# A change to a kernel

A Trainium2 kernel in Tile. Each change is traced through the code before it is run; then its result is given, and at the end why.

## The inputs

From the reference program:

~~~python
D_MODEL = 2048
BATCH = 1
SEQ = 256
DEPTH = 2
A_HEADS = 8
A_HEAD_DIM = 128
A_ROT_DIM = A_HEAD_DIM // 4
IDX_HEADS = 16
IDX_DIM = 64
IDX_ROT_DIM = IDX_DIM // 4
TOPK_MAX = 256
MLA_HEADS = 8
MLA_NOPE = 128
MLA_ROPE = 64
MLA_V = 128
Q_LORA = 512
KV_LORA = 256
FFN_DIM = -(-8 * D_MODEL // (3 * 256)) * 256
ROPE_THETA = 500000.0
MLA_ROPE_THETA = 10000.0
ALPHA = (2 * DEPTH) ** 0.25
BETA = (8 * DEPTH) ** -0.25
LN_EPS = 1e-5
RMS_EPS = 1e-6
Q_BLOCK = 128
SPARSE_Q_BLOCK = 64
A_WIDTH = A_HEADS * A_HEAD_DIM
IN_SIZES = (A_WIDTH, A_WIDTH, A_WIDTH, IDX_HEADS * IDX_DIM, IDX_HEADS, IDX_DIM, Q_LORA, KV_LORA, MLA_ROPE)
IN_COLS = sum(IN_SIZES)
kernel_name = "hybrid_dsa_mla_deepnorm_block"
_drawn_inputs = setup_inputs
def setup_inputs(seed: int = 0) -> dict:
    key = jax.random.key(seed)
    ks = jax.random.split(key, 16)
    f32 = jnp.float32
    nrm = lambda k, shape, scale: jax.random.normal(k, shape, f32) * scale
    mix_width = A_WIDTH + MLA_HEADS * MLA_V
    return {
        "x": jax.random.normal(ks[0], (BATCH, SEQ, D_MODEL), f32),
        "positions": jnp.broadcast_to(jnp.arange(SEQ, dtype=jnp.int32), (BATCH, SEQ)),
        "w_in": nrm(ks[1], (DEPTH, D_MODEL, IN_COLS), D_MODEL ** -0.5),
        "g_cq": 1.0 + nrm(ks[2], (DEPTH, Q_LORA), 0.02),
        "g_ckv": 1.0 + nrm(ks[3], (DEPTH, KV_LORA), 0.02),
        "w_uq": nrm(ks[4], (DEPTH, Q_LORA, MLA_HEADS * (MLA_NOPE + MLA_ROPE)), Q_LORA ** -0.5),
        "w_ukv": nrm(ks[5], (DEPTH, KV_LORA, MLA_HEADS * (MLA_NOPE + MLA_V)), KV_LORA ** -0.5),
        "w_o": nrm(ks[6], (DEPTH, mix_width, D_MODEL), BETA * mix_width ** -0.5),
        "ln1_g": 1.0 + nrm(ks[7], (DEPTH, D_MODEL), 0.02),
        "ln1_b": nrm(ks[8], (DEPTH, D_MODEL), 0.02),
        "w_gate": nrm(ks[9], (DEPTH, D_MODEL, FFN_DIM), D_MODEL ** -0.5),
        "w_up": nrm(ks[10], (DEPTH, D_MODEL, FFN_DIM), D_MODEL ** -0.5),
        "w_down": nrm(ks[11], (DEPTH, FFN_DIM, D_MODEL), BETA * FFN_DIM ** -0.5),
        "ln2_g": 1.0 + nrm(ks[12], (DEPTH, D_MODEL), 0.02),
        "ln2_b": nrm(ks[13], (DEPTH, D_MODEL), 0.02),
    }
def setup_inputs(seed=0):
    import zlib
    import numpy as np
    out = dict(_drawn_inputs(seed))
    spreads = {}
    factors = {'g_cq': 8.0, 'g_ckv': 8.0}
    for name, (base, spread) in spreads.items():
        noise = np.random.default_rng([zlib.crc32(name.encode()), seed]).standard_normal(out[name].shape)
        drawn = base * np.exp(spread * noise) if base else spread * noise
        out[name] = __import__('jax').numpy.asarray(drawn.astype(out[name].dtype))
    for name, factor in factors.items():
        out[name] = (out[name] * factor).astype(out[name].dtype)
    return out
~~~

## The kernel

This version passes the check below. Parts that the changes do not touch are left out, as marked.

~~~python
import math
from contextlib import ExitStack
import numpy as np
import concourse.bass as bass
import concourse.tile as tile
from concourse import mybir
from concourse._compat import with_exitstack
from concourse.masks import make_identity
F32 = mybir.dt.float32
F32R = mybir.dt.float32r
I32 = mybir.dt.int32
AF = mybir.ActivationFunctionType
ALU = mybir.AluOpType
AX = mybir.AxisListType
PSUM = bass.MemoryType.PSUM
P = 128
D = 2048
S = 256
NT = S // P
DEPTH = 2
A_HEADS, A_DIM, A_ROT = 8, 128, 32
I_HEADS, I_DIM, I_ROT = 16, 64, 16
M_HEADS, M_NOPE, M_ROPE, M_V = 8, 128, 64, 128
QL, KVL = 512, 256
FFN = 5632
TOPK = min(256, S // 4)
THETA, M_THETA = 500000.0, 10000.0
ALPHA = (2 * DEPTH) ** 0.25
LN_EPS, RMS_EPS = 1e-5, 1e-6
A_SCALE = A_DIM ** -0.5
M_SCALE = (M_NOPE + M_ROPE) ** -0.5
IW_SCALE = I_HEADS ** -0.5 * I_DIM ** -0.5
BIG = 1e38
MASKED = -3.0e38
TAKEN = -3.4e38
KU = 2
C = 512
NKT = D // P
NFC = FFN // C
RAW = 4
UNITS, MORE = 5, 2
RAWMORE, RAWSUM = 3, 2
HALF = NKT // KU // 2
SOONER = 60
SOON = 200
FIRSTD = 3
T2, T2MORE = 4, 7
QI0, TA, QI1, TB, KA0, QA0, VA0, KA1, QA1, VA1 = range(10)
IN_BLOCKS = [(3072, 512), (4096, 512), (3584, 512), (4608, 400), (1024, 512), (0, 512),
             (2048, 512), (1536, 512), (512, 512), (2560, 512)]
def _freqs():
    def f(theta, rot):
        half = rot // 2
        e = np.float32(-2.0) * np.arange(half, dtype=np.float32) / np.float32(rot)
        return [float(v) for v in np.float32(theta) ** e]
    return f(THETA, A_ROT) + f(M_THETA, M_ROPE)
@with_exitstack
def hybrid_trunk(ctx: ExitStack, tc: tile.TileContext, x, xt_in, pos, w_in, g_cq, g_ckv, w_uq,
                 w_ukv, w_o, ln1_g, ln1_b, ln1_T, w_gu, w_down, ln2_g, ln2_b, ln2_T, out):
    nc = tc.nc
    const = ctx.enter_context(tc.tile_pool(name="const", bufs=1))
    sb = ctx.enter_context(tc.tile_pool(name="sb", bufs=1))
    ps = ctx.enter_context(tc.tile_pool(name="ps", bufs=1, space=PSUM))
    uid = [0]
    def nm(s):
        uid[0] += 1
        return f"{s}{uid[0]}"
    def t8(shape, dt, s):
        return sb.tile(shape, dt, name=nm(s), tag="a8", bufs=10)
    phase = {"name": None, "pool": None, "cm": None, "n": 0}
    def turn(name):
        if phase["cm"] is not None:
            phase["cm"].__exit__(None, None, None)
        phase["cm"] = None
        if name is not None:
            phase["cm"] = tc.tile_pool(name=nm(name), bufs=1)
            phase["pool"] = phase["cm"].__enter__()
        phase["name"] = name
    def pt(shape, dt, s, tag=None, bufs=1):
        assert phase["name"] == "att"
        return phase["pool"].tile(shape, dt, name=nm(s), tag=tag or s, bufs=bufs)
    def t4(shape, dt, s):
        return pt(shape, dt, s, "a4", 8)
    def t2(shape, s, dt=F32):
        if phase["name"] == "att":
            phase["t2"] = phase.get("t2", 0) + 1
            if phase["t2"] * T2MORE % (T2 + T2MORE) < T2MORE:
                return pt(shape, dt, s, "t2", T2MORE)
        return sb.tile(shape, dt, name=nm(s), tag="t2", bufs=T2)
    def small(shape, s, bufs=4):
        return sb.tile(shape, F32, name=nm(s), tag=s, bufs=bufs)
    turns = {}
    def bank(i, s):
        return ps.tile([P, C], F32, name=nm(s), tag=f"b{i}", bufs=1)
    def in_turn(s, first, n):
        turns[s] = turns.get(s, -1) + 1
        return bank(first + turns[s] % n, s)
    def acc():
        return in_turn("acc", 0, 4)
    def trp():
        return in_turn("tr", 4, 2)
    def att():
        return ps.tile([P, 2, C], F32, name=nm("att"), tag="b67", bufs=1)
    mm = nc.tensor.matmul
    def f(ap):
        return ap.bitcast(F32)
    xt = [t8([P, D], F32, "x") for _ in range(NT)]
    xh = [t8([P, NKT, P], F32R, "xh") for _ in range(NT)]
    xl = [t8([P, NKT, P], F32R, "xl") for _ in range(NT)]
    def load_xT(u):
        ks = slice(KU * u, KU * u + KU)
        s = t2([P, NT, KU, P], "xs")
        nc.sync.dma_start(s, xt_in[u])
        for t in range(NT):
            split(xh[t][:, ks, :], xl[t][:, ks, :], s[:, t])
    def load_x():
        for t in range(NT):
            nc.sync.dma_start(xt[t], x[t * P:(t + 1) * P, :])
    ident = const.tile([P, P], F32, name="ident")
    masks = {}
    mhalf = const.tile([P, 1], F32, name="mhalf")
    make_identity(nc, ident)
    def make_masks():
        cmask, selmask = (pt([P, S], F32, s) for s in ("cmask", "selmask"))
        masks.update(c=cmask, sel=selmask)
        nc.gpsimd.memset(cmask, 0.0)
        nc.gpsimd.affine_select(out=cmask[:, P:], in_=cmask[:, P:], compare_op=ALU.is_ge, fill=MASKED,
                                base=0, pattern=[[-1, P]], channel_multiplier=1)
        nc.vector.tensor_scalar(selmask, cmask, 1.0 / 3.0, -BIG, ALU.mult, ALU.add)
    def causal(m, t):
        return m if t else m[:, P:]
    freqs = _freqs()
    NF = len(freqs)
    cosA = const.tile([P, NT, 16], F32, name="cosA")
    cosM = const.tile([P, NT, 32], F32, name="cosM")
    sinA = const.tile([P, NT, 2, 16], F32, name="sinA")
    sinM = const.tile([P, NT, 2, 32], F32, name="sinM")
    def rope_tables():
        work = t2([P, 9, NF], "rope")
        invf = work[:, 8, :]
        for i, v in enumerate(freqs):
            nc.gpsimd.memset(invf[:, i:i + 1], v)
        pos_i = const.tile([P, NT], I32, name="pos_i")
        with nc.allow_non_contiguous_dma(reason="one position per partition"):
            nc.gpsimd.dma_start(pos_i, pos.rearrange("o (t p) -> p (o t)", p=P))
        pos_f = const.tile([P, NT], F32, name="pos_f")
        nc.vector.tensor_copy(pos_f, pos_i)
        a, ab = work[:, 0:2, :], work[:, 6:8, :]
        for t in range(NT):
            nc.vector.tensor_scalar(a[:, t, :], invf, pos_f[:, t:t + 1], None, ALU.mult)
        af = a.rearrange("p t f -> p (t f)")
        k, kh = (work[:, i:i + 2, :].rearrange("p t f -> p (t f)") for i in (2, 4))
# ... lines 153 to 161 left out
        def rounded(dst, src, scale):
            nc.vector.tensor_scalar(dst, src, scale, magic, ALU.mult, ALU.add)
            nc.vector.tensor_scalar(dst, dst, magic, None, ALU.subtract)
        def take(m):
            for c in parts:
                nc.vector.scalar_tensor_tensor(af, m, -c, af, op0=ALU.mult, op1=ALU.add)
        rounded(k, af, 1.0 / two_pi)
        rounded(kh, k, 2.0 ** -11)
        nc.vector.tensor_scalar(kh, kh, 2.0 ** 11, None, ALU.mult)
        nc.vector.tensor_tensor(k, k, kh, op=ALU.subtract)
        for c in parts:
            for m in (kh, k):
                nc.vector.scalar_tensor_tensor(af, m, -c, af, op0=ALU.mult, op1=ALU.add)
        rounded(k, af, 1.0 / two_pi)
        take(k)
        pi = float(np.nextafter(np.float32(math.pi), np.float32(0)))
        nc.vector.tensor_scalar(af, af, pi, -pi, ALU.min, ALU.max)
        hp = const.tile([P, 1], F32, name="hp")
        nc.vector.memset(hp, math.pi / 2)
        nc.vector.scalar_tensor_tensor(ab.rearrange("p t f -> p (t f)"), af, -1.0, af, op0=ALU.mult, op1=ALU.max)
        for c, s, lo, hi in ((cosA, sinA, 0, 16), (cosM, sinM, 16, 48)):
            nc.scalar.activation(c, ab[:, :, lo:hi], AF.Sin, bias=hp, scale=-1.0)
            nc.scalar.activation(s[:, :, 1, :], a[:, :, lo:hi], AF.Sin)
            nc.vector.tensor_scalar(s[:, :, 0, :], s[:, :, 1, :], -1.0, None, ALU.mult)
    def rope(dst, src, nh, hd, rot, cos, sin):
        half = rot // 2
        s3 = src.rearrange("p (h d) -> p h d", d=hd)
        d3 = dst.rearrange("p (h d) -> p h d", d=hd)
        a = t2([P, nh, 2, half], "ra")
# ... lines 191 to 199 left out
    def step(task):
        try:
            task[0] = units_gone[0] + (next(task[1]) or 1)
        except StopIteration:
            tasks.remove(task)
    def tick():
        units_gone[0] += 1
        for task in list(tasks):
            if task in tasks and task[0] <= units_gone[0]:
                step(task)
    def spawn(gen):
        task = [0, gen]
        tasks.append(task)
        step(task)
        return task
    def behind(*before):
        while any(b in tasks for b in before):
            yield 1
    def finish(*ends):
        while any(e in tasks for e in ends):
            for task in list(tasks):
                if any(e in tasks for e in ends):
                    step(task)
    def some(key, have, more):
        if phase["name"] == "more":
            phase[key] = phase.get(key, 0) + 1
            if phase[key] * more % (have + more) < more:
                return phase["pool"], more
        return sb, have
    def load_raw(src, n):
        pool, bufs = some("raw", RAW, RAWMORE)
        raw = pool.tile([P, KU * C], F32, name=nm("raw"), tag="raw", bufs=bufs)
        nc.sync.dma_start(raw[:, :n], src)
        return raw
    def load_sum(a, b):
        raw = phase["pool"].tile([P, KU * C], F32, name=nm("sum"), tag="sum", bufs=RAWSUM)
        nc.sync.dma_start(raw, a)
        nc.gpsimd.dma_start(raw, b, accum_op=ALU.add)
        return raw
    def parts(raw, n, own=None):
        if own is not None:
            wh, wl = own[:, 0], own[:, 1]
        else:
            pool, bufs = some("n", UNITS, MORE)
            wh = pool.tile([P, KU * C], F32R, name=nm("wh"), tag="wh", bufs=bufs)
            wl = pool.tile([P, KU * C], F32R, name=nm("wl"), tag="wl", bufs=bufs)
        nc.scalar.activation(wh[:, :n], raw[:, :n], AF.Copy)
        nc.vector.tensor_tensor(wl[:, :n], raw[:, :n], f(wh[:, :n]), op=ALU.subtract)
        return wh[:, :n].rearrange("p (k c) -> p k c", k=KU), wl[:, :n].rearrange("p (k c) -> p k c", k=KU)
    def load_unit(src, n):
        return parts(load_raw(src, n), n)
    def proj(units, lhs, n, before=None, split_t=None, banks=None):
        o = [bank(i, "acc") for i in banks] if banks else [acc() for _ in range(NT)]
        loaded = []
        last = len(units) - 1
        def go(t, u):
            (wh, wl), ks = loaded[u], units[u][1]
            for j, k in enumerate(ks):
                h, l = lhs(t, k)
                a, b = wh[:, j, :n], wl[:, j, :n]
                first, final = u == 0 and j == 0, u == last and j == len(ks) - 1
                mm(o[t][:, :n], h, a, start=first, stop=False)
                mm(o[t][:, :n], h, b, start=False, stop=False)
                mm(o[t][:, :n], l, a, start=False, stop=final)
        for u, (src, ks) in enumerate(units):
            if before is not None:
                before(u)
            loaded.append(load_unit(src, src.shape[-1]))
            for t in range(1 if split_t else NT):
                go(t, u)
            tick()
        if split_t:
            split_t()
            for u in range(len(units)):
                go(1, u)
                tick()
        return o
    def transpose4(srcs, psum):
        for i, s in enumerate(srcs):
            nc.tensor.transpose(psum[:, i * P:(i + 1) * P], s, ident)
    def split(hi, lo, src):
        nc.scalar.activation(hi, src, AF.Copy)
        nc.vector.tensor_tensor(lo, src, f(hi), op=ALU.subtract)
    def xlhs(xh, xl):
        return lambda t, k: (xh[t][:, k, :], xl[t][:, k, :])
    def moments(y):
        st = small([P, D // C, 6], "bnst")
        for c in range(D // C):
            nc.vector.bn_stats(st[:, c, :], y[:, c * C:(c + 1) * C])
        mv = small([P, 2], "bnmv")
        nc.vector.bn_aggr(mv, st.rearrange("p c s -> p (c s)"))
        rs = small([P, 1], "bnrs")
        ve = small([P, 1], "bnve")
        nc.vector.tensor_scalar(ve, mv[:, 1:2], LN_EPS, None, ALU.add)
        nc.gpsimd.tensor_tensor(rs, ve, mhalf, op=ALU.pow)
        return mv[:, 0:1], rs
    def normalise(y, m):
        mu, rs = m
        for c in range(D // C):
            sl = slice(c * C, (c + 1) * C)
            nc.vector.tensor_scalar(y[:, sl], y[:, sl], mu, rs, ALU.subtract, ALU.mult)
            yield c, sl
    def norm_T(gbT, y, hi, lo, wait):
        for _ in normalise(y, moments(y)):
            pass
        yield wait
        pair = att()
        for c in range(D // C):
# ... lines 308 to 317 left out
    def load_gbT(src):
        gbT = sb.tile([P, 2, NKT], F32, name=nm("gbT"), tag="gbT", bufs=2)
        nc.gpsimd.dma_start(gbT, src)
        return gbT
    def load_gb(g, b, sl):
        gc, bc = t2([P, C], "g"), t2([P, C], "b")
        nc.gpsimd.dma_start(gc, g[sl].partition_broadcast(P))
        nc.gpsimd.dma_start(bc, b[sl].partition_broadcast(P))
        return gc, bc
    def affine(g, b, c, by=None):
        sl = slice(c * C, (c + 1) * C)
        gc, bc = load_gb(g, b, sl)
        for v in (gc, bc) if by else ():
            nc.scalar.activation(v, v, AF.Copy, scale=by)
        for t in range(NT):
            nc.vector.tensor_tensor(xt[t][:, sl], xt[t][:, sl], gc, op=ALU.mult)
            nc.vector.tensor_tensor(xt[t][:, sl], xt[t][:, sl], bc, op=ALU.add)
    def gains():
        g, b, b2 = (t8([P, D], F32, s) for s in ("gall", "ball", "ball"))
        for d, v in ((g, ln2_g), (b, ln2_b), (b2, ln2_b)):
            nc.gpsimd.dma_start(d, v[DEPTH - 1].partition_broadcast(P))
        return g, b, b2
# ... lines 340 to 344 left out
        def store(v, c0, n, queue=nc.sync):
            queue.dma_start(out[t * P:(t + 1) * P, c0:c0 + n], v)
# ... lines 347 to 370 left out
    def softmax_head(lg, t, n):
        mx = small([P, 1], "mx")
        nc.vector.tensor_reduce(mx, lg, axis=AX.X, op=ALU.max, negate=True)
        sm = small([P, 1], "sm")
        nc.scalar.activation(lg, lg, AF.Exp, bias=mx, accum_out=sm)
        rc = small([P, 1], "rc")
        nc.vector.reciprocal(rc, sm)
        nc.vector.tensor_scalar(lg, lg, rc, None, ALU.mult)
    def attend(logits_of, scale, bias, v_of, oh, ol, h0):
        lgs = []
        lp = att()
        logits_of(h0, [[lp[:, j, 0:P], lp[:, j, P:3 * P]] for j in range(2)])
        for t in range(NT):
            n = P * (t + 1)
            lg = t2([P, 2, n], "lg")
            nc.vector.scalar_tensor_tensor(lg, lp[:, :, t * P:t * P + n], scale,
                                           bias[t].unsqueeze(1).to_broadcast([P, 2, n]), op0=ALU.mult, op1=ALU.add)
            for j in range(2):
                softmax_head(lg[:, j, :], t, n)
            lgs.append(lg)
        yield 3
        prs = []
        for j in range(2):
            tp = trp()
            transpose4([lgs[0][:, j, :], lgs[1][:, j, 0:P], lgs[1][:, j, P:]], tp)
            pr = t2([P, 3 * P], "pr")
            nc.scalar.activation(pr, tp[:, :3 * P], AF.Copy)
            prs.append(pr)
        yield 1
        op = trp()
        for j, pr in enumerate(prs):
            v0, v1 = v_of(h0 + j)
            ov = op[:, j * S:(j + 1) * S]
            mm(ov, v0, pr[:, 0:S], start=True, stop=False)
            mm(ov[:, P:], v1, pr[:, S:], start=False, stop=True)
        split(oh.rearrange("p j t -> p (j t)"), ol.rearrange("p j t -> p (j t)"), op)
    def layer(l, xh, xl, norms, last):
        xk = xlhs(xh, xl)
        def in_chunk(b, before=None, split_t=None):
            n = IN_BLOCKS[b][1]
            return proj([(w_in[b][l, u], range(u * KU, (u + 1) * KU)) for u in range(NKT // KU)], xk, n,
                        before, split_t)
        def transpose_out(s, dst):
            tp = trp()
            transpose4([s[:, j * P:(j + 1) * P] for j in range(4)], tp)
            nc.scalar.activation(dst, tp.rearrange("p (k t) -> p k t", k=4), AF.Copy)
# ... lines 417 to 429 left out
        def dup_rope(src, cos, sin, rot):
            s = t2([P, 2, 64], "dup")
            nc.scalar.activation(s[:, 0, :], src, AF.Copy)
            rope(s[:, 0, :], src, 1, 64, rot, cos, sin)
            nc.vector.tensor_copy(s[:, 1, :], s[:, 0, :])
            return s
        def dup_T(s, tp):
            transpose4([s.rearrange("p a b -> p (a b)")], tp)
        def dup_out(dst, t, tp):
            nc.scalar.activation(dst[:, t * P:(t + 1) * P], tp[:, :P], AF.Copy)
# ... lines 440 to 450 left out
        def rms(src, n, g):
            y = t2([P, n], "rn")
            ss = small([P, 1], "ss")
            nc.scalar.activation(y, src, AF.Square, accum_out=ss)
            ve = small([P, 1], "rve")
            nc.gpsimd.tensor_scalar(ve, ss, 1.0 / n, RMS_EPS, ALU.mult, ALU.add)
            rs = small([P, 1], "rrs")
            nc.gpsimd.tensor_tensor(rs, ve, mhalf, op=ALU.pow)
            nc.vector.scalar_tensor_tensor(y, src, rs, g, op0=ALU.mult, op1=ALU.mult)
            return y
        def rms_T(y, n, tp):
            transpose4([y[:, i * P:(i + 1) * P] for i in range(n // P)], tp)
        def rms_out(n, dst, t, tp):
            tv = tp[:, :n].rearrange("p (k t) -> p k t", t=P)
            with tc.high_priority(offset=SOON):
                split(dst[:, 0, :, t * P:(t + 1) * P], dst[:, 1, :, t * P:(t + 1) * P], tv)
        def tb_post(o):
            gq = t2([P, QL], "gq")
            gk = t2([P, KVL], "gk")
            nc.gpsimd.dma_start(gq, g_cq[l].partition_broadcast(P))
            nc.gpsimd.dma_start(gk, g_ckv[l].partition_broadcast(P))
            ckv = t2([P, NT, KVL], "ckv")
            sd = []
            for t in range(NT):
                nc.scalar.activation(cq[t][:, 432:512], o[t][:, 0:80], AF.Copy)
                nc.scalar.activation(ckv[:, t, :], o[t][:, 80:336], AF.Copy)
                sd.append(dup_rope(o[t][:, 336:400], cosM[:, t], sinM[:, t], M_ROPE))
            ys = [(rms(ckv[:, t, :], KVL, gk), rms(cq[t], QL, gq)) for t in range(NT)]
            yield 3
            for t, (yk, yq) in enumerate(ys):
                if t:
                    yield 2
                tp, tq = trp(), trp()
                rms_T(yk, KVL, tp[:, P:])
                dup_T(sd[t], tp)
                rms_T(yq, QL, tq)
                rms_out(KVL, ckvT, t, tp[:, P:])
                dup_out(kpT, t, tp)
                rms_out(QL, cqT, t, tq)
        def indexer():
            yield from behind(p_ta, p_qi0, p_qi1)
            score = [pt([P, P * (t + 1)], F32, f"score{t}") for t in range(NT)]
            for t in range(NT):
                n = P * (t + 1)
                per = C // n
                for h0 in range(0, I_HEADS, 2 * per):
# ... lines 497 to 508 left out
                    for j in range(per):
                        for r in range(2):
                            h = h0 + 2 * j + r
                            nc.vector.scalar_tensor_tensor(
                                score[t], rl[r][:, j, :], wi[t][:, h:h + 1],
                                causal(masks["c"], t) if h == 0 else score[t], op0=ALU.mult, op1=ALU.add)
                    yield 2
            for t in range(NT):
                for _ in range(TOPK // 8):
                    m8 = small([P, 8], "m8")
                    nc.vector.max(m8, score[t])
                    nc.vector.match_replace(score[t], m8, score[t], TAKEN)
                    yield 1
                nc.vector.tensor_scalar(bias[t], score[t], (MASKED + TAKEN) / 2, BIG, ALU.is_le, ALU.mult)
                nc.vector.tensor_tensor(bias[t], bias[t], causal(masks["sel"], t), op=ALU.add)
        def cqk(t, k):
            return cqT[:, 0, k, t * P:(t + 1) * P], cqT[:, 1, k, t * P:(t + 1) * P]
        def ckk(t, k):
            return ckvT[:, 0, k, t * P:(t + 1) * P], ckvT[:, 1, k, t * P:(t + 1) * P]
        def nope_T(dst, blocks, nk, rhs):
            us = [load_unit(b, KU * C) for b in blocks]
            for hp in range(2):
                o = acc()
                for j in range(2):
                    h = 2 * hp + j
                    ov = o[:, j * S:(j + 1) * S]
                    for k in range(nk):
                        wh, wl = (m[:, k % KU, h * P:(h + 1) * P] for m in us[k // KU])
                        mm(ov, wh, rhs[:, 0, k, :], start=k == 0, stop=False)
                        mm(ov, wh, rhs[:, 1, k, :], start=False, stop=False)
                        mm(ov, wl, rhs[:, 0, k, :], start=False, stop=k == nk - 1)
                nc.scalar.activation(dst[:, 2 * hp:2 * hp + 2, :].rearrange("p j t -> p (j t)"), o, AF.Copy)
                if hp or nk > KU:
                    tick()
        oT = {}
        def mla_half(hf):
            qn = t4([P, 4, S], F32, "qn")
            kn = t4([P, 4, S], F32, "kn")
            vb = t4([P, NT, C], F32, "vb")
            nope_T(qn, [w_uq[hf][l, u] for u in range(2)], QL // P, cqT)
            nope_T(kn, [w_ukv[hf][l, 0]], KVL // P, ckvT)
            o = proj([(w_ukv[2 + hf][l, 0], range(2))], ckk, C)
            for t in range(NT):
                nc.scalar.activation(vb[:, t, :], o[t], AF.Copy)
            return qn, kn, vb
        def mla_attend(hp, m, wait, *before):
            yield wait
            yield from behind(*before)
            qn, kn, vb = m
            if "B" not in oT:
                oT["B"] = [t8([P, M_HEADS, S], F32R, "oB") for _ in range(2)]
            def logits(h0, dst):
                ts = [slice(t * P, (t + 1) * P) for t in range(NT)]
                for j in range(2):
                    for t in range(NT):
                        h = (h0 + j) % 4
                        mm(dst[j][t], qn[:, h, ts[t]], kn[:, h, :P * (t + 1)], start=t == 0, stop=False)
                for t in range(NT):
                    for j in range(2):
                        pr = slice(64 * j, 64 * j + 64)
                        mm(dst[j][t], qpT[pr, h0 // 2, ts[t]], kpT[pr, :P * (t + 1)], start=False, stop=t == NT - 1)
            h0 = 2 * hp
            yield from attend(logits, M_SCALE, [causal(masks["c"], t) for t in range(NT)],
                              lambda h: (vb[:, 0, (h % 4) * P:(h % 4 + 1) * P], vb[:, 1, (h % 4) * P:(h % 4 + 1) * P]),
                              oT["B"][0][:, h0:h0 + 2, :], oT["B"][1][:, h0:h0 + 2, :], h0)
        def dsa_qk(b):
            dst = t4([P, 4, S], F32, "qk")
            o = in_chunk(b)
            return dst, spawn(heads_T(o, 4, A_DIM, A_ROT, [cosA[:, t] for t in range(NT)],
                                      [sinA[:, t] for t in range(NT)], dst))
        def dsa_v(b):
            va = t4([P, NT, C], F32, "va")
            o = in_chunk(b)
            for t in range(NT):
                nc.scalar.activation(va[:, t, :], o[t], AF.Copy)
            return va
        def dsa_attend(hp, kaT, qaT, va, wait, *before):
            yield wait
            yield from behind(*before)
            if "A" not in oT:
                oT["A"] = [t8([P, A_HEADS, S], F32R, "oA") for _ in range(2)]
            def logits(h0, dst):
                for j in range(2):
                    for t in range(NT):
                        h = (h0 + j) % 4
                        mm(dst[j][t], qaT[:, h, t * P:(t + 1) * P], kaT[:, h, :P * (t + 1)], start=t == 0,
                           stop=t == NT - 1)
            h0 = 2 * hp
            yield from attend(logits, A_SCALE, bias,
                              lambda h: (va[:, 0, (h % 4) * P:(h % 4 + 1) * P], va[:, 1, (h % 4) * P:(h % 4 + 1) * P]),
                              oT["A"][0][:, h0:h0 + 2, :], oT["A"][1][:, h0:h0 + 2, :], h0)
        def aff(c):
            if l:
                affine(ln2_g[l - 1], ln2_b[l - 1], c)
        qi_whole = t8([P, I_HEADS // 2, S], F32, "qiT")
        qiT = [qi_whole[:, 0:4, :], qi_whole[:, 4:8, :]]
        if l == 0:
            turn("att")
            o = in_chunk(QI0, load_xT)
            nc.gpsimd.memset(mhalf, -0.5)
            make_masks()
            rope_tables()
        else:
            o = in_chunk(QI0, None, lambda: finish(*norms))
            turn("att")
            make_masks()
        p_qi0 = spawn(heads_T(o, 8, I_DIM, I_ROT, cosI, sinI, qiT[0]))
        kiT, kpT = pt([P, S], F32, "kiT"), pt([P, S], F32, "kpT")
        wi = [pt([P, I_HEADS], F32, "wi", bufs=2) for _ in range(NT)]
        cq = [pt([P, QL], F32, "cq", bufs=2) for _ in range(NT)]
        cqT = t8([P, 2, QL // P, S], F32R, "cqT")
        ckvT = t4([P, 2, KVL // P, S], F32R, "ckvT")
        qpT = t4([P, M_HEADS // 2, S], F32, "qpT")
        bias = [pt([P, P * (t + 1)], F32, f"selb{t}") for t in range(NT)]
        o = in_chunk(TA)
        p_ta = spawn(ta_post(o))
        o = in_chunk(QI1)
        p_qi1 = spawn(heads_T(o, 8, I_DIM, I_ROT, cosI, sinI, qiT[1]))
        p_ix = spawn(indexer())
        o = in_chunk(TB)
        p_tb = spawn(tb_post(o))
        if l == 0:
            load_x()
        ka, p_ka = dsa_qk(KA0)
        finish(p_tb)
        o = proj([(w_uq[2][l, u], range(u * KU, (u + 1) * KU)) for u in range(QL // P // KU)], cqk, C)
        p_qp = spawn(heads_T(o, M_HEADS, M_ROPE, M_ROPE, [cosM[:, t] for t in range(NT)],
                             [sinM[:, t] for t in range(NT)], qpT))
        m = mla_half(0)
        b = [spawn(mla_attend(0, m, 1, p_qp)), spawn(mla_attend(1, m, 4, p_qp))]
        qa, p_qa = dsa_qk(QA0)
        va = dsa_v(VA0)
        finish(*b)
        a = [spawn(dsa_attend(i, ka, qa, va, 1 + 3 * i, p_ix, p_ka, p_qa)) for i in range(2)]
        m = mla_half(1)
        ka, p_ka = dsa_qk(KA1)
        b = [spawn(mla_attend(2 + i, m, 1 + 3 * i)) for i in range(2)]
        aff(0)
        aff(1)
# ... lines 648 to 650 left out
        va = dsa_v(VA1)
        finish(*a, *b)
        a = [spawn(dsa_attend(2 + i, ka, qa, va, 1 + 3 * i, p_ka, p_qa)) for i in range(2)]
        def olhs(t, k):
            g, h = ("A", k) if k < A_HEADS else ("B", k - A_HEADS)
            return tuple(m[:, h, t * P:(t + 1) * P] for m in oT[g])
        first = [8, 10, 12, 14, 0, 2]
        for c in range(D // C):
            o = proj([(w_o[l, c, k // KU], range(k, k + KU)) for k in first], olhs, C)
            for t in range(NT):
                sl = xt[t][:, c * C:(c + 1) * C]
                nc.vector.scalar_tensor_tensor(sl, sl, ALPHA, o[t], op0=ALU.mult, op1=ALU.add)
        finish(*a)
        def many(shape):
            return phase["pool"].tile(shape, F32R, name=nm("many"), tag="many", bufs=1)
        def last_pass(unit, ks, lhs, then):
            us = []
            two = many([P, 2, 2, KU * C])
            for c in range(D // C):
                own = two[:, c] if c < 2 else t8([P, 2, KU * C], F32R, "own")
                us.append([load_unit(unit(c, ks[0]), KU * C), parts(load_raw(unit(c, ks[1]), KU * C), KU * C, own)])
            for t in range(NT):
                for c in range(D // C):
                    o = acc()
                    for i, k0 in enumerate(ks):
                        wh, wl = us[c][i]
                        for j in range(KU):
                            h, lo = lhs(t, k0 + j)
                            mm(o, h, wh[:, j, :], start=i == 0 and j == 0, stop=False)
                            mm(o, h, wl[:, j, :], start=False, stop=False)
                            mm(o, lo, wh[:, j, :], start=False, stop=i == len(ks) - 1 and j == KU - 1)
                        tick()
                    sl = xt[t][:, c * C:(c + 1) * C]
                    with tc.high_priority(offset=SOON):
                        nc.vector.tensor_tensor(sl, sl, o, op=ALU.add)
                then(t)
        turn("more")
        gbT = load_gbT(ln1_T[l])
        xh, xl, norms = [], [], []
        def then(t):
            xh.append(t8([P, NKT, P], F32R, "xh"))
            xl.append(t8([P, NKT, P], F32R, "xl"))
            norms.append(spawn(norm_T(gbT, xt[t], xh[t], xl[t], 5 if t else 6)))
        last_pass(lambda c, k: w_o[l, c, k // KU], [4, 6], olhs, then)
        xk = xlhs(xh, xl)
        def gu(i, fc, split_t=None):
            return proj([(w_gu[i][l, fc, u], range(u * KU, (u + 1) * KU)) for u in range(NKT // KU)], xk, C,
                        None, split_t)
        sums = {}
        def sum_operands():
            few = t8([P, 4, 2, 2, P], F32R, "few")
            for k0, n, where in ((4, 4, many([P, 4, 2, 4, P])), (2, 2, few)):
                def x(t, i):
                    ks = slice(k0 + i * NKT // 2, k0 + i * NKT // 2 + n)
                    v = t2([P, n, P], "av")
                    nc.vector.tensor_tensor(v, f(xh[t][:, ks, :]), f(xl[t][:, ks, :]), op=ALU.add)
                    return v
                def diff(i, y, z):
                    v = t2([P, n, P], "sv")
                    nc.vector.tensor_tensor(v, y, z, op=ALU.subtract)
                    hi, lo = where[:, i, 0], where[:, i, 1]
                    split(hi, lo, v)
                    for k in range(n):
                        sums[f"s{i + 1}", k0 + k] = hi[:, k, :], lo[:, k, :]
                    return v
                a21 = x(1, 0)
                s1 = diff(0, a21, x(1, 1))
                a11 = x(0, 0)
                s2 = diff(1, a11, s1)
                diff(2, a21, a11)
                diff(3, x(0, 1), s2)
        def slhs(name):
            return lambda k: sums[name, k]
        def hidden(gs, us, hT, wait):
            s = phase["pool"].tile([P, NT, C], F32, name=nm("silu"), tag="silu", bufs=1) if isinstance(gs, list) else gs
            for t in range(NT):
                nc.scalar.activation(s[:, t, :], gs[t] if isinstance(gs, list) else gs[:, t, :], AF.Silu)
            if isinstance(us, list):
                for t in range(NT):
                    nc.vector.tensor_tensor(s[:, t, :], s[:, t, :], us[t], op=ALU.mult)
            else:
                nc.vector.tensor_tensor(s, s, us, op=ALU.mult)
            yield wait
            for t in range(NT):
                tp = bank(2 + t, "tr")
                transpose4([s[:, t, j * P:(j + 1) * P] for j in range(4)], tp)
                tv = tp.rearrange("p (k t) -> p k t", k=4)
                split(hT[:, 0, :, t * P:(t + 1) * P], hT[:, 1, :, t * P:(t + 1) * P], tv)
        BANKS = {"c11": 4, "c21": 5, "p1": 0, "p5": 1, "p6": 2, "p7": 3}
        INTO = {"p2": "c11", "p4": "c21", "p3": "c12"}
        def gate_up(fc, order, between):
            o, begun = {}, set()
            def passes(name, lhs, ks, w, final):
                if name not in o:
                    if name in BANKS:
                        o[name] = bank(BANKS[name], "gu_" + name)
                    else:
                        pair = o["up"] = att()
                        o["c12"], o["c22"] = pair[:, 0, :], pair[:, 1, :]
                for j, k in enumerate(ks):
                    h, l = lhs(k)
                    a, b = w[0][:, j, :], w[1][:, j, :]
                    end = final and j == len(ks) - 1
                    mm(o[name], h, a, start=name not in begun, stop=False)
                    begun.add(name)
                    mm(o[name], h, b, start=False, stop=False)
                    mm(o[name], l, a, start=False, stop=end)
            def token(t):
                return lambda k: xk(t, k)
            def unit(u):
                return range(u * KU, (u + 1) * KU)
            def plain_quad(u, first, lastz):
                for i, col in enumerate(("c11 c21", "c12 c22")):
                    vs = (u, u + HALF)
                    ws = [load_unit(w_gu[i][l, fc, v], KU * C) for v in vs] if first else [None, None]
                    for a in range(2):
                        for b in range(2):
                            t, j = (a, b) if first else (b, a)
                            if ws[j] is None:
                                ws[j] = load_unit(w_gu[i][l, fc, vs[j]], KU * C)
                            name = col.split()[t]
                            passes(name, token(t), unit(vs[j]), ws[j], lastz and i == 1 and a == b == 1)
                        tick()
            def wino_quad(u, final):
                ADD, SUB = ALU.add, ALU.subtract
                r12 = load_sum(w_gu[1][l, fc, u], w_gu[1][l, fc, u + HALF])
                r11, r21, r22 = (load_raw(w_gu[i][l, fc, v], KU * C) for i, v in ((0, u), (0, u + HALF), (1, u + HALF)))
                def p(i, lhs, raw, ks):
                    w = parts(raw, KU * C)
                    name = INTO.get(i, i)
                    passes(name, lhs, ks, w, final)
                def on(d, x, y, op):
                    with tc.high_priority(offset=SOONER):
                        nc.vector.tensor_tensor(d, x, y, op=op)
                if final:
                    e = phase["pool"].tile([P, NT, C], F32, name=nm("e"), tag="e", bufs=1)
                    g = phase["pool"].tile([P, NT, C], F32, name=nm("g"), tag="silu", bufs=1)
                lo_, hi_ = unit(u), unit(u + HALF)
                p("p1", token(0), r11, lo_)
                if final:
                    with tc.high_priority(offset=SOONER):
                        nc.scalar.activation(e[:, 0, :], o["p1"], AF.Copy)
                p("p2", token(0), r21, hi_)
                if final:
                    on(g[:, 0, :], e[:, 0, :], o["c11"], ADD)
                tick()
                p("p3", slhs("s4"), r22, lo_)
                nc.vector.tensor_tensor(r11, r12, r11, op=ADD)
                p("p6", slhs("s2"), r11, lo_)
                if final:
                    on(e[:, 0, :], o["p6"], e[:, 0, :], SUB)
                tick()
                nc.vector.tensor_tensor(r21, r11, r21, op=ADD)
                p("p7", slhs("s3"), r12, lo_)
                if final:
                    on(e[:, 1, :], e[:, 0, :], o["p7"], ADD)
                nc.vector.tensor_tensor(r22, r11, r22, op=SUB)
                p("p4", token(1), r21, hi_)
                if final:
                    on(g[:, 1, :], o["c21"], e[:, 1, :], SUB)
                    on(e, e, o["up"], ADD)
                tick()
                p("p5", slhs("s1"), r22, lo_)
                if final:
                    on(e, e, o["p5"].unsqueeze(1).to_broadcast([P, NT, C]), ADD)
                tick()
                if final:
                    return g, e
            lastp = max(i for i, q in enumerate(order) if q[0] == "plain")
            for i, (kind, u) in enumerate(order):
                if kind == "plain":
                    plain_quad(u, i == 0, i == lastp)
                else:
                    r = wino_quad(u, i == len(order) - 1)
                if i == 0 and between:
                    between()
            return r
        def down_lhs(hTs):
            def lhs(t, k):
                h, j = hTs[k // 4], k % 4
                return h[:, 0, j, t * P:(t + 1) * P], h[:, 1, j, t * P:(t + 1) * P]
            return lhs
        def down(pair, cols):
            fcs, hTs = [h[0] for h in pair], [h[1] for h in pair]
            finish(*[h[2] for h in pair])
            per = C // P // KU
            for i, c in enumerate(cols):
                o = proj([(w_down[l, c, per * fcs[0] + u], range(u * KU, (u + 1) * KU))
                          for u in range(per * len(fcs))], down_lhs(hTs), C, None, None, (0, 1) if i % 2 else (2, 3))
                for t in range(NT):
                    d = t2([P, C], "d")
                    nc.scalar.activation(d, o[t], AF.Copy)
                    nc.gpsimd.dma_start(xt[t][:, c * C:(c + 1) * C], d, accum_op=ALU.add)
        def behind_ffn(t):
            if last:
                with tc.high_priority(offset=SOON):
                    ms.append(moments(xt[t]))
            else:
                then(t)
        held = []
        def spawn_hidden(fc, g, u):
            hT = t8([P, 2, 4, S], F32R, "hT")
            wait = 3 if fc + 1 < FIRSTD else 8 if fc + 1 < NFC else 6
            held.append((fc, hT, spawn(hidden(g, u, hT, wait))))
        def down_half(fc):
            down(held[:2], (0, 1) if fc % 2 else (2, 3))
            if fc % 2 == 0:
                del held[:2]
        def finish_hidden():
            finish(*[h[2] for h in held])
        ORDER = {1: "NSNS", 2: "NSNS"}
        UNIT = {"NSNS": (0, 2, 1, 3), "SSNS": (1, 2, 0, 3)}
        g = gu(0, 0, lambda: finish(*norms))
        affine(ln1_g[l], ln1_b[l], 0, ALPHA)
        u = gu(1, 0)
        sum_operands()
        affine(ln1_g[l], ln1_b[l], 1, ALPHA)
        spawn_hidden(0, g, u)
        for fc in range(1, NFC):
            order = ORDER.get(fc, "SSNS")
            if fc >= FIRSTD:
                down_half(fc)
                finish_hidden()
            g, u = gate_up(fc, [({"N": "plain", "S": "wino"}[k], v) for k, v in zip(order, UNIT[order])],
                           finish_hidden if fc < FIRSTD else None)
            if fc < FIRSTD:
                affine(ln1_g[l], ln1_b[l], fc + 1, ALPHA)
            spawn_hidden(fc, g, u)
        xh, xl, norms, ms = [], [], [], []
        if last:
            gb = gains()
        else:
            gbT = load_gbT(ln2_T[l])
        down(held[:2], range(D // C))
        finish(held[2][2])
        turns["acc"] = 1
        u0 = C // P // KU * (NFC - 1)
        last_pass(lambda c, k: w_down[l, c, u0 + k // KU], [0, KU], down_lhs([held[2][1]]), behind_ffn)
        if last:
            for t in range(NT):
# ... lines 891 to 893 left out
    for l in range(DEPTH):
        xh, xl, norms = layer(l, xh, xl, norms, l == DEPTH - 1)
    turn(None)
def _blocks(w, cols):
    L, K, _ = w.shape
    w = w[:, :, cols].reshape(L, K // (KU * P), KU, P, -1)
    return np.ascontiguousarray(w.transpose(0, 1, 3, 2, 4)).reshape(L, K // (KU * P), P, -1)
def kernel(**inputs):
    import concourse.bacc as bacc
    from concourse.bass_utils import run_bass_kernel_spmd
    a = {k: np.asarray(v) for k, v in inputs.items()}
    arrays = {}
    nc = bacc.Bacc("TRN2", target_bir_lowering=False, num_devices=1)
    def given(name, v):
        v = np.ascontiguousarray(v)
        arrays[f"in_{name}_dram"] = v
        return nc.dram_tensor(f"in_{name}_dram", v.shape, mybir.dt.from_np(v.dtype), kind="ExternalInput").ap()
    def columns(w, n):
        return np.stack([_blocks(w, slice(c, c + n)) for c in range(0, w.shape[2], n)], axis=1)
    x = a["x"].reshape(S, D)
    args = [given("x", x), given("xt", x.reshape(NT, P, NKT // KU, KU, P).transpose(2, 4, 0, 3, 1)), given("pos", a["positions"])]
    args.append([given(f"w_in{i}", _blocks(a["w_in"], slice(c, c + n))) for i, (c, n) in enumerate(IN_BLOCKS)])
    args += [given("g_cq", a["g_cq"]), given("g_ckv", a["g_ckv"])]
    q = np.arange(M_HEADS * (M_NOPE + M_ROPE)).reshape(M_HEADS, -1)
    pe = q[:, M_NOPE:]
    args.append([given(f"w_uq{i}", _blocks(a["w_uq"], c.reshape(-1)))
                 for i, c in enumerate((q[:4, :M_NOPE], q[4:, :M_NOPE], pe))])
    kv = np.arange(M_HEADS * (M_NOPE + M_V)).reshape(M_HEADS, -1)
    args.append([given(f"w_ukv{i}", _blocks(a["w_ukv"], c.reshape(-1)))
                 for i, c in enumerate((kv[:4, :M_NOPE], kv[4:, :M_NOPE], kv[:4, M_NOPE:], kv[4:, M_NOPE:]))])
    args.append(given("w_o", columns(a["w_o"], C)))
    args += [given("ln1_g", a["ln1_g"]), given("ln1_b", a["ln1_b"])]
# ... lines 926 to 930 left out
    args.append(nc.dram_tensor("out_0_dram", (S, D), F32, kind="ExternalOutput").ap())
    with tile.TileContext(nc) as tc:
        hybrid_trunk(tc, *args)
    r = run_bass_kernel_spmd(nc, [arrays], core_ids=[0])
    return r.results[0]["out_0_dram"].reshape(1, S, D)
~~~

## The check

Each version is built for the chip and then run in the instruction-level simulator with its race detector on. The run must end, and the outputs must be finite and agree with the reference within bounds. A version can fail by a data race, a semaphore race, a deadlock, NaN or inf, wrong values, a read of memory that it has not written, or a refusal by the build. The simulator fills memory that was never written with NaN and refuses most reads of bytes that still belong to an earlier tile. Tile gives a tile its slot at its first write; tiles of one tag take their slots in the order in which the code first writes them, while other ready work may be reordered; a deadlock over slots is found when the kernel is built.

## Change 1, to the kernel above

~~~diff
--- before.py
+++ after.py
@@ -39,12 +39,13 @@
 NFC = FFN // C
 RAW = 4
 UNITS, MORE = 5, 2
-RAWMORE, RAWSUM = 3, 2
+RAWMORE, RAWSUM = 4, 2
 HALF = NKT // KU // 2
 SOONER = 60
 SOON = 200
 FIRSTD = 3
-T2, T2MORE = 4, 7
+T2, T2MORE = 4, 6
+ALLFROM, EARLY = 4, 0
 QI0, TA, QI1, TB, KA0, QA0, VA0, KA1, QA1, VA1 = range(10)
 IN_BLOCKS = [(3072, 512), (4096, 512), (3584, 512), (4608, 400), (1024, 512), (0, 512),
              (2048, 512), (1536, 512), (512, 512), (2560, 512)]
@@ -61,6 +62,7 @@
     const = ctx.enter_context(tc.tile_pool(name="const", bufs=1))
     sb = ctx.enter_context(tc.tile_pool(name="sb", bufs=1))
     ps = ctx.enter_context(tc.tile_pool(name="ps", bufs=1, space=PSUM))
+    hbm = ctx.enter_context(tc.tile_pool(name="hbm", bufs=1, space=bass.MemoryType.DRAM))
     uid = [0]
     def nm(s):
         uid[0] += 1
@@ -597,6 +599,33 @@
             yield from attend(logits, A_SCALE, bias,
                               lambda h: (va[:, 0, (h % 4) * P:(h % 4 + 1) * P], va[:, 1, (h % 4) * P:(h % 4 + 1) * P]),
                               oT["A"][0][:, h0:h0 + 2, :], oT["A"][1][:, h0:h0 + 2, :], h0)
+        ready = {}
+        def presums():
+            for fc in range(ALLFROM, NFC):
+                u = EARLY
+                def load(i, v):
+                    d = pt([P, KU * C], F32, "q", bufs=4)
+                    nc.gpsimd.dma_start(d, w_gu[i][l, fc, v])
+                    return d
+                b12, b22 = load(1, u), load(1, u + HALF)
+                yield 1
+                b11 = load(0, u)
+                yield 1
+                b21 = load(0, u + HALF)
+                yield 3
+                nc.vector.tensor_tensor(b12, b12, b22, op=ALU.add)
+                nc.vector.tensor_tensor(b11, b12, b11, op=ALU.add)
+                yield 1
+                nc.vector.tensor_tensor(b22, b11, b22, op=ALU.subtract)
+                nc.vector.tensor_tensor(b21, b11, b21, op=ALU.add)
+                yield 1
+                ready[fc] = {}
+                for i, (name, v) in enumerate((("p7", b12), ("p6", b11), ("p5", b22), ("p4", b21))):
+                    d = hbm.tile([P, KU * C], F32, name=nm("q"), tag=f"{l}_{fc}_{name}", bufs=1)
+                    nc.gpsimd.dma_start(d, v)
+                    ready[fc][name] = d
+                    if i % 2:
+                        yield 2
         def aff(c):
             if l:
                 affine(ln2_g[l - 1], ln2_b[l - 1], c)
@@ -629,6 +658,7 @@
         p_tb = spawn(tb_post(o))
         if l == 0:
             load_x()
+        early = spawn(presums())
         ka, p_ka = dsa_qk(KA0)
         finish(p_tb)
         o = proj([(w_uq[2][l, u], range(u * KU, (u + 1) * KU)) for u in range(QL // P // KU)], cqk, C)
@@ -684,6 +714,7 @@
                     with tc.high_priority(offset=SOON):
                         nc.vector.tensor_tensor(sl, sl, o, op=ALU.add)
                 then(t)
+        finish(early)
         turn("more")
         gbT = load_gbT(ln1_T[l])
         xh, xl, norms = [], [], []
@@ -697,9 +728,8 @@
             return proj([(w_gu[i][l, fc, u], range(u * KU, (u + 1) * KU)) for u in range(NKT // KU)], xk, C,
                         None, split_t)
         sums = {}
-        def sum_operands():
-            few = t8([P, 4, 2, 2, P], F32R, "few")
-            for k0, n, where in ((4, 4, many([P, 4, 2, 4, P])), (2, 2, few)):
+        def sum_operands(*groups):
+            for k0, n, where in groups:
                 def x(t, i):
                     ks = slice(k0 + i * NKT // 2, k0 + i * NKT // 2 + n)
                     v = t2([P, n, P], "av")
@@ -771,9 +801,10 @@
                             name = col.split()[t]
                             passes(name, token(t), unit(vs[j]), ws[j], lastz and i == 1 and a == b == 1)
                         tick()
-            def wino_quad(u, final):
+            def wino_quad(u, final, made):
                 ADD, SUB = ALU.add, ALU.subtract
-                r12 = load_sum(w_gu[1][l, fc, u], w_gu[1][l, fc, u + HALF])
+                if not made:
+                    r12 = load_sum(w_gu[1][l, fc, u], w_gu[1][l, fc, u + HALF])
                 r11, r21, r22 = (load_raw(w_gu[i][l, fc, v], KU * C) for i, v in ((0, u), (0, u + HALF), (1, u + HALF)))
                 def p(i, lhs, raw, ks):
                     w = parts(raw, KU * C)
@@ -795,33 +826,39 @@
                     on(g[:, 0, :], e[:, 0, :], o["c11"], ADD)
                 tick()
                 p("p3", slhs("s4"), r22, lo_)
-                nc.vector.tensor_tensor(r11, r12, r11, op=ADD)
-                p("p6", slhs("s2"), r11, lo_)
+                if made:
+                    r6, r7, r4, r5 = (load_raw(ready[fc][i], KU * C) for i in ("p6", "p7", "p4", "p5"))
+                else:
+                    nc.vector.tensor_tensor(r11, r12, r11, op=ADD)
+                    r6, r7, r4, r5 = r11, r12, r21, r22
+                p("p6", slhs("s2"), r6, lo_)
                 if final:
                     on(e[:, 0, :], o["p6"], e[:, 0, :], SUB)
                 tick()
-                nc.vector.tensor_tensor(r21, r11, r21, op=ADD)
-                p("p7", slhs("s3"), r12, lo_)
+                if not made:
+                    nc.vector.tensor_tensor(r21, r11, r21, op=ADD)
+                p("p7", slhs("s3"), r7, lo_)
                 if final:
                     on(e[:, 1, :], e[:, 0, :], o["p7"], ADD)
-                nc.vector.tensor_tensor(r22, r11, r22, op=SUB)
-                p("p4", token(1), r21, hi_)
+                if not made:
+                    nc.vector.tensor_tensor(r22, r11, r22, op=SUB)
+                p("p4", token(1), r4, hi_)
                 if final:
                     on(g[:, 1, :], o["c21"], e[:, 1, :], SUB)
                     on(e, e, o["up"], ADD)
                 tick()
-                p("p5", slhs("s1"), r22, lo_)
+                p("p5", slhs("s1"), r5, lo_)
                 if final:
                     on(e, e, o["p5"].unsqueeze(1).to_broadcast([P, NT, C]), ADD)
                 tick()
                 if final:
                     return g, e
-            lastp = max(i for i, q in enumerate(order) if q[0] == "plain")
+            lastp = max((i for i, q in enumerate(order) if q[0] == "plain"), default=None)
             for i, (kind, u) in enumerate(order):
                 if kind == "plain":
                     plain_quad(u, i == 0, i == lastp)
                 else:
-                    r = wino_quad(u, i == len(order) - 1)
+                    r = wino_quad(u, i == len(order) - 1, kind == "made")
                 if i == 0 and between:
                     between()
             return r
@@ -830,7 +867,7 @@
                 h, j = hTs[k // 4], k % 4
                 return h[:, 0, j, t * P:(t + 1) * P], h[:, 1, j, t * P:(t + 1) * P]
             return lhs
-        def down(pair, cols):
+        def down(pair, cols, between=None):
             fcs, hTs = [h[0] for h in pair], [h[1] for h in pair]
             finish(*[h[2] for h in pair])
             per = C // P // KU
@@ -841,6 +878,8 @@
                     d = t2([P, C], "d")
                     nc.scalar.activation(d, o[t], AF.Copy)
                     nc.gpsimd.dma_start(xt[t][:, c * C:(c + 1) * C], d, accum_op=ALU.add)
+                if i == 0 and between:
+                    between()
         def behind_ffn(t):
             if last:
                 with tc.high_priority(offset=SOON):
@@ -852,26 +891,28 @@
             hT = t8([P, 2, 4, S], F32R, "hT")
             wait = 3 if fc + 1 < FIRSTD else 8 if fc + 1 < NFC else 6
             held.append((fc, hT, spawn(hidden(g, u, hT, wait))))
+        def first_operands():
+            sum_operands((0, 2, phase["pool"].tile([P, 4, 2, 2, P], F32R, name=nm("few"), tag="few", bufs=1)))
         def down_half(fc):
-            down(held[:2], (0, 1) if fc % 2 else (2, 3))
+            down(held[:2], (0, 1) if fc % 2 else (2, 3), first_operands if fc == ALLFROM - 1 else None)
             if fc % 2 == 0:
                 del held[:2]
         def finish_hidden():
             finish(*[h[2] for h in held])
-        ORDER = {1: "NSNS", 2: "NSNS"}
-        UNIT = {"NSNS": (0, 2, 1, 3), "SSNS": (1, 2, 0, 3)}
+        ORDER = {1: "NSNS", 2: "NSNS", 3: "SSNS"}
+        UNIT = {"NSNS": (0, 2, 1, 3), "SSNS": (1, 2, 0, 3), "SSQS": (1, 2, EARLY, 3)}
         g = gu(0, 0, lambda: finish(*norms))
         affine(ln1_g[l], ln1_b[l], 0, ALPHA)
         u = gu(1, 0)
-        sum_operands()
+        sum_operands((4, 4, many([P, 4, 2, 4, P])), (2, 2, t8([P, 4, 2, 2, P], F32R, "few")))
         affine(ln1_g[l], ln1_b[l], 1, ALPHA)
         spawn_hidden(0, g, u)
         for fc in range(1, NFC):
-            order = ORDER.get(fc, "SSNS")
+            order = ORDER.get(fc, "SSQS")
             if fc >= FIRSTD:
                 down_half(fc)
                 finish_hidden()
-            g, u = gate_up(fc, [({"N": "plain", "S": "wino"}[k], v) for k, v in zip(order, UNIT[order])],
+            g, u = gate_up(fc, [({"N": "plain", "S": "wino", "Q": "made"}[k], v) for k, v in zip(order, UNIT[order])],
                            finish_hidden if fc < FIRSTD else None)
             if fc < FIRSTD:
                 affine(ln1_g[l], ln1_b[l], fc + 1, ALPHA)
@@ -903,7 +944,7 @@
     from concourse.bass_utils import run_bass_kernel_spmd
     a = {k: np.asarray(v) for k, v in inputs.items()}
     arrays = {}
-    nc = bacc.Bacc("TRN2", target_bir_lowering=False, num_devices=1)
+    nc = bacc.Bacc("TRN2", target_bir_lowering=False, num_devices=1, dynamic_dma_scratch_size=4096)
     def given(name, v):
         v = np.ascontiguousarray(v)
         arrays[f"in_{name}_dram"] = v
~~~

### Trace

1. The hunks in order.
- Constants: `RAWMORE` 3→4 (tag `raw`, more pool), `T2MORE` 7→6 (tag `t2`, att pool), `ALLFROM, EARLY = 4, 0`.
- New DRAM pool `hbm`.
- `presums`: four `q` tiles [128,1024] fp32 per fc in the att pool, four adds, four DRAM tiles per (l, fc).
- `spawn(presums())` after `tb_post`; `finish(early)` before `turn("more")`.
- `sum_operands(*groups)` takes its groups from the caller.
- `wino_quad(u, final, made)`: with `made`, r6, r7, r4, r5 are loaded from `ready[fc]`.
- `lastp` gets `default=None`.
- `down` gains `between`; `first_operands` writes tag `few` (more pool) at fc 3.
- Order "SSQS" for fc 4..10, units (1, 2, 0, 3).
- `dynamic_dma_scratch_size=4096`.

2. Do the presums equal the inline sums? Inline: r12 = B12+B22; `r11 = r12 + r11`; `r21 = r11 + r21`; `r22 = r11 - r22`. In `presums`: b12 = b12+b22, b11 = b12+b11, b22 = b11−b22, b21 = b11+b21. The loads are `load(1,0)`, `load(1,4)`, `load(0,0)`, `load(0,4)`, matching `(0, u), (0, u + HALF), (1, u + HALF)` with u = 0, HALF = 4. Names: p7=b12=r7, p6=b11=r6, p5=b22=r5, p4=b21=r4, and the read order `("p6", "p7", "p4", "p5")` matches `r6, r7, r4, r5`. With `made`, p1, p2, p3 use the unsummed r11, r21, r22, as needed. The algebra agrees.

3. Who writes `ready[fc]` before it is read? `range(ALLFROM, NFC)` gives fc 4..10; "SSQS" is used where `ORDER.get` misses, also 4..10. `finish(early)` drains the generator before the FFN. Each DRAM tile has its own tag `f"{l}_{fc}_{name}"`, is a pool tile, and Tile orders the gpsimd store before the sync load. All 1024 columns are written. The gpsimd DMAs are fp32 to fp32 between HBM and SBUF, which is legal.

4. Are the `sums` for unit 0 there? The made quad reads `sums["s1..s4", 0..1]` through `lo_` = range(0,2). `first_operands` passes (0, 2, few): `x(t,i)` slices k 0:2 and 8:10, writing keys 0 and 1. It runs in `down_half(3)` with cols (0,1), after i == 0. `xh`, `xl` still name the ln1 lists, since the reassignment comes after the fc loop. First read is at fc 4. Groups (4,4) and (2,2) are the same as before and cover units 2, 3 and 1. `few` has bufs 1 in a pool opened per layer, written once.

5. `first_operands` takes `t2` tiles from `sb` with bufs 4. Order: d, d, a21, x11, s1, a11, s2, v2, x01, v3. When s2 is written, a21, s1, a11 are live and x11 is released: four slots. v2 takes s1's slot, whose readers (split, s2) precede it. x01 takes a slot from a21, a11 or v2, all read by then; v3 takes another. The two `d` tiles release once their accumulating DMAs finish, and those wait on nothing later. No cycle forms.

6. PSUM flags without a plain quad. In "SSQS" the first quad is wino, u=1. `passes` sets `start=name not in begun`: p1 bank 0, c11 bank 4 (via p2), c12 `b67` half 0 (via p3), p6 bank 2, p7 bank 3, c21 bank 5 (via p4), p5 bank 1. Each gets start on its first matmul and stop in the final quad.

7. Who writes c22? `pair[:, 1, :]` is `o["c22"]`. `INTO = {"p2": "c11", "p4": "c21", "p3": "c12"}` has no entry for c22, and `BANKS` has none. The only path is `plain_quad`, through `"c12 c22".split()[1]`. In "NSNS" and "SSNS" one plain quad writes it. In "SSQS" the kinds are wino, wino, made, wino, so no matmul writes `pair[:, 1, :]`. The final quad still runs `on(e, e, o["up"], ADD)`, and `o["up"]` is the whole [P, 2, C] pair. At fc 4 of layer 0 VectorE reads 512 fp32 per partition of bank 7 that this tile never wrote. The slot of `b67` (bufs 1) was last held by fc 3's pair, whose plain quad wrote those bytes. The simulator refuses this VectorE read of bytes that belong to an earlier tile. Algebraically c22 would need to be zero here: e1 = (p6−p1)+p7, then +c22, then +p5. Stale data would also give wrong values. This occurs on every schedule.

8. Slots of `raw` in the made quad. The split is `n*4 % 8 < 4`: even calls go to the more pool (4 slots), odd calls to `sb` (4 slots). Seven loads are r11, r21, r22, r6, r7, r4, r5, at most four per pool. Each is released after `parts`, which needs `wh`/`wl` slots freed by earlier matmuls. No raw is read by a later inline add in this quad, so each release depends on earlier code only.

9. Slots of `q`. Four tiles per fc are live on four slots. The fc+1 load `b12` waits for the store of a fc tile, issued earlier on the gpsimd queue, and that store waits on adds already traced. The adds wait on loads written 3 to 5 ticks earlier. The chain points backwards in code order, so it resolves.

10. `T2MORE` = 6. The split is `n*6 % 10 < 6`: n=1 gives 6 (sb), 2 gives 2, 3 gives 8 (sb), 4 gives 4, 5 gives 0; two in five go to `sb`. In `tb_post` the live tiles are gq, gk, ckv, two dup, the rope temporaries and four rn. gq, gk and ckv release after the rms calls, leaving six across `yield 3`, against ten slots. `rope` and `heads_T` are partly left out, so their extra tiles cannot be counted. A build deadlock is possible but not shown.

11. Space per partition. Att pool: `q` adds 4×4096 = 16384 bytes, `t2` loses 2048; net +14336. More pool: one `raw` adds 4096, `few` adds 4·2·2·128·4 = 8192; net +12288. The Trainium skill, page "SBUF — State Buffer", states that 16 KiB per partition is reserved for DMA descriptor scratch; 4096 frees 12288. The more phase is balanced exactly. For the att phase: before, att held a4 32768, t2 14336, masks 2048, kiT and kpT 2048, wi 128, cq 4096, bias and score 3072 = 58496; now 72832. More holds wh/wl 16384, raw 16384, sum 8192, many 16384, silu and e 8192, few 8192 = 73728, previously 61440. The att pool stays under the more pool, so it fits where that one does. Whether the smaller descriptor ring suffices for the gpsimd DMAs, the Trainium skill does not say.

12. Weighing. The sums, the DRAM round trip and the new operand groups close in steps 2 to 5. Slot deadlock in the att phase and the smaller scratch are possible but unproven. The read of `o["up"]` half 1 in step 7 is certain, first at layer 0, fc 4, where bank 7 still holds fc 3's tile. The forecast is a refused read of another tile's data.

Verdict before the run: it reads memory that it has not written, or goes out of bounds (chance of passing: 4 in 100).

### Result

The version read memory that it had not written, or went out of bounds.

~~~text
RuntimeError: Attempt to read data for psum tensor att1220_5632 (id: 158) accessed memory that's potentially conflicting with
  - att1110_5120 (line 105, id: 145)
~~~

## Trying a fix

Step 7 found this: "att1220_5632" (id 158) is the `b67` pair of fc 4, "att1110_5120" (id 145) that of fc 3, whose bytes half 1 still holds. A repair can leave half 1 out of the `o["up"]` add when no plain quad wrote it.

~~~diff
--- before.py
+++ after.py
@@ -846,5 +846,8 @@
                 if final:
                     on(g[:, 1, :], o["c21"], e[:, 1, :], SUB)
-                    on(e, e, o["up"], ADD)
+                    if "c22" in begun:
+                        on(e, e, o["up"], ADD)
+                    else:
+                        on(e[:, 0, :], e[:, 0, :], o["c12"], ADD)
                 tick()
                 p("p5", slhs("s1"), r5, lo_)
~~~

`begun` holds "c22" only after a plain quad, so fc 1 to 3 keep the whole add and "SSQS" reads only `c12`, which `p3` wrote. Half 1 is then p6 − p1 + p7 + p5, which is complete. No tile or byte is added, and the build had already ended. What remains is what the stop hid: values of the presums, the later reads of the DRAM tiles, races in layer 1 and the smaller scratch. Passing is likely. Chance of passing: 88 in 100.

The patched version passed the check.

The run confirms that the `"c22" in begun` branch removes the refused read and that the values agree; the presums and DRAM reads passed too. The patched version was not run on a chip. The patch cures the fault: without a plain quad, c22 has no term, so `e[:, 1, :]` needs nothing there. It adds no order and gives up no part of the change. The code shows no other line that reads `o["up"]`.

## Why change 1 failed

The rule is the check's: most reads of bytes that still belong to an earlier tile are refused, this VectorE read among them. Before the change every order held at least one "N", so `plain_quad` wrote c22 before the final `wino_quad` read the whole pair.

A chip would likely be harmed too (not run). The Trainium skill, page "PSUM — Partial Sum Buffer", states that bytes no matmul writes keep their old data. fc 3's c22 sums would be added into the up projection of token tile 1 for fc 4 to 10.

The trace in hindsight. The forecast was right, and step 7 decided it. Two details are false, and neither touches the verdict. Step 7 gives "NSNS" one plain quad, but it has two. Step 9 puts the loads 3 to 5 ticks before the adds, but by the yields each add comes 4 to 6 ticks after the loads it reads. Recounts hold: the att pool 58496 then 72832, the more pool 61440 then 73728, and 12288 freed from the scratch if `dynamic_dma_scratch_size` counts bytes per partition, which is not shown. The patched version keeps `T2MORE` 6, the `q` slots and `dynamic_dma_scratch_size=4096`, so the doubts of steps 10 and 11 are settled for the build and the simulator; on a chip the smaller scratch is not run. Step 10 rested on left-out lines of `rope` and `heads_T`; the att sum in step 11 omits any tiles in left-out lines. The trace named no second fault, and the run showed none.

To carry over. When a schedule drops the last instance of one kind of step, list every buffer that the shared epilogue reads, including each half of a paired tile. Check that some remaining step writes each part before the read, or that the epilogue leaves out a part that has no term.
